# A change to a kernel

A Trainium2 kernel in Tile. Each change is traced through the code before it is run; then its result is given, and at the end why.

## The inputs

From the reference program:

~~~python
D_MODEL = 1024
BATCH = 1
SEQ = 512
DEPTH = 2
CHUNK = 64
N_MIXERS = 2
HEAD_SIZE = 64
N_HEADS = D_MODEL // HEAD_SIZE
D_FF = 4 * D_MODEL
CONV_WIDTH = 3
D_DECAY_LORA = 64
D_AAA_LORA = 64
D_MV_LORA = 32
D_GATE_LORA = 160
N_CONV_LAYERS = (DEPTH + 1) // 2
N_RWKV_LAYERS = DEPTH // 2
N_VRES = max(N_RWKV_LAYERS - 1, 0)
N_MOD = 6
NORM_EPS = 1e-6
GN_EPS = 64e-5
N_A_LAYERS = DEPTH // 2
N_B_LAYERS = DEPTH - N_A_LAYERS
GDN_HEADS = 8
GDN_DK = 128
GDN_DV = 128
GDN_KDIM = GDN_HEADS * GDN_DK
GDN_VDIM = GDN_HEADS * GDN_DV
QKV_DIM = 2 * GDN_KDIM + GDN_VDIM
GDN_PROJ_DIM = QKV_DIM + GDN_VDIM + 2 * GDN_HEADS
CONV_WIDTH_2 = 4
SB_HEADS = 8
SB_DH = D_MODEL // SB_HEADS
SB_DIM = SB_HEADS * SB_DH
Q_BLOCK = 128
D_FF_2 = -(-8 * D_MODEL // (3 * 256)) * 256
EPS = 1e-6
_drawn_inputs = setup_inputs
def setup_inputs(seed=0):
    out = dict(first_inputs(seed))
    for name, value in second_inputs(seed + 1).items():
        if name != "x":
            out[name + "_2"] = value
    return out
def setup_inputs(seed=0):
    import zlib
    import numpy as np
    out = dict(_drawn_inputs(seed))
    spreads = {}
    factors = {'rw_w1': 8.0,
     'rw_w2': 8.0,
     'rw_a0': 7.363,
     'rw_a1': 7.137,
     'rw_a2': 7.176,
     'rw_k_k': 2.97,
     'rw_ln_w': 7.011,
     'rw_ln_b': 8.0,
     'attn_norm_2': 5.245,
     'ffn_norm_2': 5.213,
     'gdn_o_gain_2': 8.0,
     'kv_norm_2': 24.507,
     'k_gain_2': 24.186,
     'sb_q_gain_2': 23.656}
    for name, (base, spread) in spreads.items():
        noise = np.random.default_rng([zlib.crc32(name.encode()), seed]).standard_normal(out[name].shape)
        drawn = base * np.exp(spread * noise) if base else spread * noise
        out[name] = __import__('jax').numpy.asarray(drawn.astype(out[name].dtype))
    for name, factor in factors.items():
        out[name] = (out[name] * factor).astype(out[name].dtype)
    return out
~~~

## The kernel

This version passes the check below. Parts that the changes do not touch are left out, as marked.

~~~python
from contextlib import ExitStack
import numpy as np
import concourse.bass as bass
import concourse.tile as tile
from concourse import mybir
from concourse._compat import with_exitstack
F32 = mybir.dt.float32
F32R = mybir.dt.float32r
AF = mybir.ActivationFunctionType
ALU = mybir.AluOpType
P = 128
S = 512
D = 1024
KD = 8
# ... lines 15 to 17 left out
def _vec_names():
# ... lines 19 to 23 left out
    for i in range(2):
        for j in range(6):
            names.append(f"ada_b{i}{j}")
# ... lines 27 to 31 left out
    names.append("cc")
    return names
VEC = {n: i * KD for i, n in enumerate(_vec_names())}
NVEC = len(VEC) * KD
VEC_OG = NVEC
VEC_KG = NVEC + 1
VEC_QG = NVEC + 2
NVEC += 3
CST = {}
# ... lines 41 to 48 stand in the diff
NCST = _c
def _consts():
    c = np.zeros((P, NCST), np.float32)
    i = np.arange(P)
    def put(n, a):
        o, w = CST[n]
        c[:, o:o + w] = a
    blk = (i[:, None] // 64) == (i[None, :] // 64)
    put("ident", np.eye(P))
    put("bd1", blk)
# ... lines 59 to 78 stand in the diff
    kt = k // P
    return np.ascontiguousarray(w.reshape(kt, P, m // bc, bc).transpose(2, 1, 0, 3)).reshape(m // bc, P, kt * bc)
def _cols(*ws, width=P):
    n = ws[0].shape[1] // width
    return np.concatenate([w[:, j * width:(j + 1) * width] for j in range(n) for w in ws], axis=1)
def _feat(v):
    return np.asarray(v).reshape(KD, P).T
def layout(I):
    I = {k: np.asarray(v) for k, v in I.items()}
    A = {}
    A["x"] = np.ascontiguousarray(I["x"][0].T.reshape(KD, P, S).transpose(1, 0, 2))
    vec = np.zeros((P, NVEC), np.float32)
    def put(n, v):
        vec[:, VEC[n]:VEC[n] + KD] = _feat(v)
    for i in range(2):
        for j in range(2):
            put(f"norm_g{i}{j}", I["norm_g"][i, j])
# ... lines 96 to 158 left out
NRAW = 4
NSPL = 2
PSB = {"mm": 2, "pA": 2, "pB": 2, "pC": 1, "pO": 1}
class Ctx:
    pass
class Kern:
    def __init__(self, ctx, tc, A, out):
        self.ctx, self.tc, self.nc, self.A, self.out = ctx, tc, tc.nc, A, out
        self.const = ctx.enter_context(tc.tile_pool(name="const", bufs=1))
        self.wp = ctx.enter_context(tc.tile_pool(name="wp", bufs=3))
        self.pp = ctx.enter_context(tc.tile_pool(name="pp", bufs=1, space=bass.MemoryType.PSUM))
# ... lines 170 to 183 left out
    def C(self, n):
        if n in self.fill:
            return self.fill[n][:, :]
        o, w = CST[n]
        return self.cst[:, o:o + w]
    def V(self, n, k=None):
        o = VEC[n]
        return self.vec[:, o:o + KD] if k is None else self.vec[:, o + k:o + k + 1]
    def phase(self, name):
        st = ExitStack()
        self.tmp = st.enter_context(self.tc.tile_pool(name="t" + name, bufs=2))
        return st
    def t(self, pool, tag, shape=(P, S), dt=F32, bufs=None):
        if tag in ("c0", "c1", "c2"):
            bufs = 1
        return pool.tile(list(shape), dt, tag=tag, name=tag, bufs=bufs)
    def ps(self, tag):
        return self.pp.tile([P, S], F32, tag=tag, name=tag, bufs=PSB[tag])
    def psa(self, tag="pA"):
        return self.ps("pA")
    def psm(self):
        return self.ps("mm")
    def wstream(self, src, kt=KD):
        nc = self.nc
        for ap in src:
            raw = self.t(self.wp, "raw", (P, KD, P), F32, NRAW)
            rv = raw[:, :kt, :]
            nc.sync.dma_start(rv, ap.rearrange("p (k c) -> p k c", k=kt))
            yield self.wsplit(rv, kt)
# ... lines 213 to 217 left out
    def mm(self, w, ahi, alo, ps=None, kt=KD, start=True, stop=True, msz=P):
# ... lines 219 to 231 left out
        ps = [self.psm(), self.psm()]
# ... lines 233 to 241 left out
        for _ in range(n - 2):
            yield self.mm(next(ws), ahi, alo)
    def pmul(self, out, a, b, op=ALU.mult):
        self.nc.gpsimd.tensor_tensor(out, a, b, op)
# ... lines 246 to 272 left out
        ps = self.psa("adaps")
        for q in range(2):
            nc.tensor.matmul(ps[:, q:q + 1], acc[:, q * P:(q + 1) * P], self.C("one"), start=True, stop=True)
# ... lines 276 to 278 left out
        for _ in range(n):
# ... lines 280 to 290 left out
    def rstd(self, ps, eps, out=None, scale=-0.5, tag="t1"):
        nc = self.nc
        l = self.t(self.tmp, tag)
        nc.scalar.activation(l, ps, AF.Ln, bias=self.C(eps))
        r = out if out is not None else self.t(self.tmp, "t2" if tag == "t1" else "c2")
        nc.scalar.activation(r, l, AF.Exp, scale=scale)
# ... lines 297 to 300 left out
        nc.scalar.activation(t, r, AF.Square, scale=float(np.sqrt(0.5)))
        nc.vector.scalar_tensor_tensor(t, ps, eps, t, ALU.add, ALU.mult)
        nc.vector.scalar_tensor_tensor(r, t, 1.5, r, ALU.subtract, ALU.mult, reverse0=True)
        return r
    def norm_rstd(self, out=None):
        ps = self.psa("normps")
        self.nc.tensor.matmul(ps, self.C("onesD"), self.ss, start=True, stop=True)
        return self.rstd(ps, "eps6", out)
    def modulated(self, pool, i, j, tag, keep=None):
        nc = self.nc
        r = self.norm_rstd()
        sh, sc = self.mod[i][3 * j], self.mod[i][3 * j + 1]
        G = self.t(self.tmp, "G", (P, KD))
# ... lines 314 to 330 left out
    def add_x(self, ps, m, gate=None, last=None):
# ... lines 332 to 338 left out
    def conv_mixer(self):
        nc, A = self.nc, self.A
        with self.phase("cv"), self.tc.tile_pool(name="cv", bufs=1) as pool:
# ... lines 342 to 344 left out
            U = [pool.tile([P, S + 2], F32, name=f"cu{i}") for i in range(2)]
# ... lines 346 to 374 left out
        ws = self.tiles(self.wstream([self.A[name][b] for b in range(8)]), 8, yh, yl)
# ... lines 376 to 378 left out
    def out_proj2(self, name, pool, tag, Y, gate=None):
        src = self.A[name]
# ... lines 381 to 387 left out
        raw = self.t(self.wp, "raw", (P, KD, P), F32, NRAW)
# ... lines 389 to 394 left out
    def mlp(self, i):
        nc, A = self.nc, self.A
        with self.phase("mlp"), self.tc.tile_pool(name="mlp", bufs=1) as pool:
# ... lines 398 to 411 left out
            def down(q, g):
                ws = self.wstream([A["mw2"][(i * 4 + q) * 8 + b] for b in range(8)])
                for m in range(KD):
                    ps = self.mm(next(ws), *g)
# ... lines 416 to 422 left out
                prev = cur
            down(3, prev)
    def table(self, after=None, name="natural_log_exp_and_others"):
        if after is None:
            self.nc.scalar.preload_act_table_set(name)
# ... lines 428 to 487 stand in the diff
                self.rwkv_proj(pool, scr, mr, nrm)
            yk = outer.enter_context(tc.tile_pool(name="ry", bufs=1))
            Y = [self.t(yk, f"y{k}") for k in range(KD)]
            with self.phase("rb"), tc.tile_pool(name="rb", bufs=1) as pool:
                self.table(self.last_act)
                omk = self.t(pool, "omk", (P, KD))
                nc.vector.tensor_scalar(omk, self.V("k_a"), -1.0, 1.0, ALU.mult, ALU.add)
# ... lines 495 to 508 stand in the diff
    def rwkv_proj(self, pool, scr, mr, nrm):
        nc, A = self.nc, self.A
        tt, stt, ts = nc.vector.tensor_tensor, nc.vector.scalar_tensor_tensor, nc.vector.tensor_scalar
        act = nc.scalar.activation
        def T(tag, shape=(P, S), bufs=1):
            return self.t(pool, tag, shape, F32, bufs)
        rr = self.norm_rstd()
        sh, scl = self.mod[1][0], self.mod[1][1]
        G = self.t(self.tmp, "G", (P, KD))
        stt(G, scl, 1.0, self.V("norm_g10"), ALU.add, ALU.mult)
# ... lines 519 to 521 left out
        def mixk(j, k, hi, lo):
            t = self.t(self.tmp, "t3")
            stt(t, xx[k], self.V(f"mu{j}", k), h[k][:, 1:], ALU.mult, ALU.add)
# ... lines 525 to 535 left out
        def lora(j, c0, ns, ps, start=True, stop=True):
            w = []
            for n in ns:
                raw = self.t(self.wp, "raw", (P, KD, P), F32, NRAW)[:, :, :n]
# ... lines 540 to 566 left out
        def w2(m, c0):
            raw = self.t(self.wp, "raw", (P, KD, P), F32, NRAW).rearrange("p k c -> p (k c)")[:, :256]
# ... lines 569 to 593 left out
        ws = self.tiles(self.wstream(wk), 8, *mr)
        for m in range(2):
            kout(m, next(ws))
        pw = self.ps("pB")
        lora(1, 0, (P,), (pw,), stop=False)
        kout(2, next(ws))
        lora(4, P, (P,), (pw,), start=False)
        kout(3, next(ws))
        Tw, Ta = small(AF.Tanh, pw[0:64, :]), small(AF.Copy, pw[64:P, :])
        pg, pg2 = self.ps("pB"), self.ps("pC")
# ... lines 604 to 616 left out
        for m in range(5, 8):
            lora2(2 * m - 10)
            lora2(2 * m - 9)
            kout(m, next(ws))
        lora2(6)
        lora2(7)
        with ExitStack() as es:
            for i in sig:
                es.enter_context(self.tc.issue_after(i.ins))
            self.last_act = act(nrm[:, :, :], nrm[:, :, :], AF.Sqrt)
        nc.vector.reciprocal(nrm[:, :, :], nrm[:, :, :])
        ws = self.tiles(self.wstream(wv), 8, *mv)
        mix(0, mr)
        for m in range(KD):
            t = self.t(self.tmp, "t2")
# ... lines 632 to 655 stand in the diff
            for k in range(KD):
                if k == 4 and m < KD - 1:
                    wq.append(next(ws))
                for j, (a, b) in enumerate(((hi, mr[0]), (hi, mr[1]), (lo, mr[0]))):
# ... lines 660 to 671 stand in the diff
            nc.scalar.copy(v3(nb), nrm[:, m, :][:, :, None].to_broadcast([P, 8, 64]))
            cs = T("cs", (P, 8, 65))
            nc.vector.tensor_tensor_scan(f2(cs), f2(one65), f2(lw), 0.0, ALU.mult, ALU.add)
            mid = T("mid", (P, 8))
            nc.vector.tensor_copy(mid, cs[:, :, 32])
            yield
            pn = self.psa()
            for c in range(4):
                nc.tensor.transpose(pn[:, c * P:(c + 1) * P], nb[:, c * P:(c + 1) * P], self.C("ident"))
            yield
# ... lines 682 to 712 stand in the diff
            yield
# ... lines 714 to 842 stand in the diff
            act(sq, yps, AF.Square)
            yield
            yield
            yield
            pv = self.psm()
            mmul(pv, self.C("bdm"), sq, start=True, stop=True)
            yield
            rr = self.rstd(pv, "epsg", tag="c1")
            yield
            yield
            yc = self.t(self.tmp, "c0")
            tt(yc, yps, rr, ALU.mult)
            act(yc, yc, AF.Identity, bias=self.V("ln_b", m), scale=self.V("ln_w", m))
            yield
            yield
            self.pmul(yc, yc, bov, ALU.add)
            yield
            yield
            self.pmul(Y[m], g, yc)
        tc = self.tc
        seen = len(nc.cur_bb.bb.instructions)
# ... lines 864 to 900 stand in the diff
                    p = last.get(i.engine)
                    if p is not None:
# ... lines 903 to 908 stand in the diff
                                                                   space=bass.MemoryType.DRAM) as dp:
            rb = self.t(pool, "rfin")
            self.norm_rstd(rb)
            fa = self.t(pool, "fa", (P, KD))
            nc.vector.tensor_tensor(fa, self.V("final_g"), self.V("attn_norm0"), ALU.mult)
            ah, al = self.gained(pool, lambda k: fa[:, k:k + 1], "a")
            for k in range(KD):
                nc.vector.scalar_tensor_tensor(self.x[k], self.x[k], self.V("final_g", k), rb, ALU.mult, ALU.mult)
                self.sumsq(k, k == 0)
            r12 = self.t(pool, "r12")
            self.norm_rstd(r12)
            nc.vector.tensor_tensor(r12, r12, rb, ALU.mult)
# ... lines 921 to 928 left out
            pt = self.psa("gt")
            for c in range(4):
                nc.tensor.matmul(pt[:, c * 16:(c + 1) * 16], ab[:, c * P:(c + 1) * P], self.C("ident")[:16, :16],
                                 start=True, stop=True)
            nat = self.t(pool, "gnat", (P, 4, 16))
            nc.scalar.copy(nat, pt[:, :64].rearrange("p (c h) -> p c h", c=4))
            beta = self.t(pool, "beta", (P, 4, 8))
            self.sigmoid(beta, nat[:, :, 0:8])
            hd = self.t(pool, "hd", (P, 16))
# ... lines 938 to 944 left out
            pt = self.psa("gt")
            gf = g.rearrange("p c h -> p (c h)")
            nc.tensor.matmul(pt[:, 0:32], self.C("tri_incl"), gf, start=True, stop=True)
            nc.tensor.matmul(pt[:, 32:64], self.C("ones1"), gf, start=True, stop=True)
            ngc = self.t(pool, "ngc", (P, 4, 8))
            gc = pt[:, 0:32].rearrange("p (c h) -> p c h", c=4)
            nc.scalar.activation(ngc, gc, AF.Copy, scale=-1.0)
            kdc = self.t(pool, "kdc", (P, 4, 8))
            nc.vector.tensor_tensor(kdc, pt[:, 32:64].rearrange("p (c h) -> p c h", c=4), ngc, ALU.add)
            nc.scalar.activation(kdc, kdc, AF.Exp)
            pr = self.psa("gr")
            for c in range(4):
                nc.tensor.matmul(pr[0:8, c * P:(c + 1) * P], g[:, c, :], self.C("tri_incl"), start=True, stop=True)
            gcr = self.t(pool, "gcr", (8, S))
            nc.scalar.copy(gcr, pr[0:8, :])
            ber = self.t(pool, "ber", (8, S))
            self.sigmoid(ber, ab[0:8, :])
            rows = dp.tile([2, 8, S], F32, name="rows")
            nc.sync.dma_start(rows[0], gcr)
# ... lines 964 to 969 stand in the diff
            pads = {t: [self.t(pool, f"pad{t}{i}", (P, S + 3)) for i in range(1)] for t in "qkv"}
            for t in "qkv":
# ... lines 972 to 978 stand in the diff
        e = self.t(pool, tag, shape)
        nc.scalar.activation(e, z, AF.Abs)
        nc.scalar.activation(e, e, AF.Exp, scale=-1.0)
        nc.scalar.activation(e, e, AF.Ln, bias=self.C("one"))
        nc.vector.scalar_tensor_tensor(out, z, 0.0, e, ALU.max, ALU.add)
        return e
    def sigmoid(self, e, c, eng=None):
        nc = self.nc
        n = e.shape[0]
        (eng or nc.gpsimd).tensor_scalar(e, c, -40.0, None, ALU.max)
        nc.scalar.activation(e, e, AF.Exp, scale=-1.0)
        nc.scalar.activation(e, e, AF.Ln, bias=self.C("one")[:n])
        nc.scalar.activation(e, e, AF.Exp, scale=-1.0)
    def silu(self, pool, c):
# ... lines 993 to 999 stand in the diff
            return self.t(pool, tag, shape, F32, bufs)
        def v3(a):
            return a.rearrange("p (c t) -> p c t", c=4)
        gcb, beb = T("gcb"), T("beb")
        nc.sync.dma_start(gcb, rows[0, hd:hd + 1, :].to_broadcast([P, S]))
        nc.sync.dma_start(beb, rows[1, hd:hd + 1, :].to_broadcast([P, S]))
        egb = T("egb", bufs=2)
        nc.scalar.activation(egb, gcb, AF.Exp)
        tt(v3(gcb), v3(gcb), self.C("addm")[:, None, :].to_broadcast([P, 4, P]), ALU.add)
        Dm = T("Dm")
        for c in range(4):
            nc.scalar.activation(Dm[:, c * P:(c + 1) * P], gcb[:, c * P:(c + 1) * P], AF.Exp,
                                 bias=ngc[:, c, hd:hd + 1])
        s = {}
        for t in "qkv":
            ps = self.mm(next(ws), ah, al)
# ... lines 1016 to 1023 left out
            if t != "v":
# ... lines 1025 to 1028 left out
                rr = self.rstd(pn, "eps6")
                stt(c, c, 128.0 ** -0.5 if t == "q" else 1.0, rr, ALU.mult, ALU.mult)
        ps = self.mm(next(ws), ah, al)
# ... lines 1032 to 1037 left out
        LT, At = T("LT"), T("At", bufs=2)
        pk, pq = self.psa("pk"), self.psa("pq")
        for c in range(4):
            sl = slice(c * P, (c + 1) * P)
            nc.tensor.matmul(pk[:, sl], k[:, sl], kb[:, sl], start=True, stop=True)
            nc.tensor.matmul(pq[:, sl], k[:, sl], q[:, sl], start=True, stop=True)
        tt(At, pq, Dm, ALU.mult)
        tt(v3(Dm), v3(Dm), self.C("strict")[:, None, :].to_broadcast([P, 4, P]), ALU.mult)
        stt(LT, pk, -1.0, Dm, ALU.mult, ALU.mult)
        pk, pv = self.psa("pkt"), self.psa("pvt")
        kd, bv = T("kd", bufs=2), T("bv", bufs=2)
        for c in range(4):
            sl = slice(c * P, (c + 1) * P)
            nc.tensor.transpose(pk[:, sl], k[:, sl], self.C("ident"))
            nc.tensor.transpose(pv[:, sl], v[:, sl], self.C("ident"))
        for c in range(4):
            sl = slice(c * P, (c + 1) * P)
            nc.scalar.activation(kd[:, sl], pk[:, sl], AF.Copy, scale=kdc[:, c, hd:hd + 1])
            nc.scalar.activation(bv[:, sl], pv[:, sl], AF.Copy, scale=beta[:, c, hd:hd + 1])
# ... lines 1057 to 1070 stand in the diff
            sl = slice(c * P, (c + 1) * P)
            pp = self.ps("pC")
            pr, pu, pS = pp[:, 0:P], pp[:, P:2 * P], pp[:, 2 * P:3 * P]
            if c > 0:
                nc.tensor.matmul(pr, ke[:, sl], Sst, start=True, stop=True)
                rhs = T("rhs", (P, P), 2)
                tt(rhs, bv[:, sl], pr, ALU.subtract)
            else:
                rhs = bv[:, sl]
            nc.tensor.matmul(pu, XT[:, c], rhs, start=True, stop=True)
            U = T("U", (P, P), 2)
            nc.scalar.copy(U, pu)
            if c < 3:
                nc.tensor.matmul(pS, kd[:, sl], U, start=True, stop=True)
                Sn = T("S", (P, P), 2)
# ... lines 1086 to 1100 left out
        rr = self.rstd(pn, "eps6", tag="c1")
        tt(o, o, rr, ALU.mult)
        stt(o, o, self.vec[:, VEC_OG:VEC_OG + 1], z, ALU.mult, ALU.mult)
    def ffn(self, i, last=False):
        nc, A = self.nc, self.A
        with self.phase("ffn"), self.tc.tile_pool(name="ffn", bufs=1) as pool:
            rb = self.t(pool, "rb")
            ah, al = self.gained(pool, lambda k: self.V(f"ffn_norm{i}", k), "a")
            self.norm_rstd(rb)
            ws = self.tiles(self.wstream([A["fgu"][i * 44 + b] for b in range(44)]), 44, ah, al)
            def up(n):
                hh, hl = self.acts(pool, "g", bufs=2)
                for m in range(n):
                    pg, pu = next(ws), next(ws)
# ... lines 1115 to 1126 left out
            def down(q, g):
                n = FCH[q][1]
                o = offs[i * 3 + q]
                src = A["fdn"][o:o + n * P * D].rearrange("(b p c) -> b p c", b=8, p=P)
# ... lines 1131 to 1144 left out
    def sb(self):
        nc, A, tc = self.nc, self.A, self.tc
        with self.phase("sb"), tc.tile_pool(name="sb", bufs=1) as pool:
# ... lines 1148 to 1156 left out
            O = [self.t(pool, f"o{k}") for k in range(KD)]
# ... lines 1158 to 1161 left out
    def sb_head(self, pool, h, ws, ka, qa, rb, qg, O):
        nc = self.nc
        tt, stt = nc.vector.tensor_tensor, nc.vector.scalar_tensor_tensor
        def T(tag, shape=(P, S), bufs=1):
            return self.t(pool, tag, shape, F32, bufs)
        def normed(ps, tag, gain):
# ... lines 1168 to 1173 left out
            rr = self.refine(self.rstd(pn, "eps6"), pn, 1e-6)
            stt(a, a, gain, rr, ALU.mult, ALU.mult)
            return a
        R = self.t
        k = normed(self.mm(next(ws), *ka), "sk", self.vec[:, VEC_KG:VEC_KG + 1])
        ps = self.mm(next(ws), *ka)
# ... lines 1180 to 1185 left out
            nc.tensor.transpose(pv[:, sl], v[:, sl], self.C("ident"))
# ... lines 1187 to 1195 left out
            pz = self.ps("pB")
# ... lines 1197 to 1230 left out
        on = (lambda n: phases is None or n in phases)
# ... lines 1232 to 1288 left out
~~~

## The check

Each version is built for the chip and then run in the instruction-level simulator with its race detector on. The run must end, and the outputs must be finite and agree with the reference within bounds. A version can fail by a data race, a semaphore race, a deadlock, NaN or inf, wrong values, a read of memory that it has not written, or a refusal by the build. The simulator fills memory that was never written with NaN and refuses most reads of bytes that still belong to an earlier tile. Tile gives a tile its slot at its first write; tiles of one tag take their slots in the order in which the code first writes them, while other ready work may be reordered; a deadlock over slots is found when the kernel is built.

## Change 1, to the kernel above

~~~diff
--- before.py
+++ after.py
@@ -41,8 +41,8 @@
 _c = 0
 for _n, _w in (
     ("ident", 128), ("bd1", 128), ("hsel", 2), ("bdc", 128), ("bdm", 128),
-    ("strict_bd", 128), ("incl_st", 64), ("addm", 128), ("strict", 128), ("tri_incl", 128), ("suffix", 128),
-    ("lv2", 128), ("lv4", 128), ("lv8", 128), ("lv16", 128), ("lv32", 128), ("id64", 64), ("lc1", 64),
+    ("ms", 128), ("addm", 128), ("strict", 128), ("tri_incl", 128), ("suffix", 128),
+    ("lv16", 64), ("lv32", 64),
     ):
     CST[_n] = (_c, _w)
     _c += _w
@@ -59,20 +59,15 @@
     put("hsel", blk[:, ::64])
     put("bdc", np.eye(P) - blk / 64.0)
     put("bdm", blk / 64.0)
-    put("strict_bd", blk & (i[:, None] < i[None, :]))
-    put("incl_st", (i[:, None] % 64) <= i[None, :64])
+    put("ms", np.concatenate([(i[:, None] % 64) < i[None, :64], (i[:, None] % 64) <= i[None, :64]], axis=1))
     put("addm", np.where(i[None, :] >= i[:, None], 0.0, NEG))
     put("strict", i[:, None] < i[None, :])
     put("tri_incl", i[:, None] <= i[None, :])
     put("suffix", i[:, None] > i[None, :])
-    for b in (1, 2, 4, 8, 16, 32):
-        same = (i[:, None] // (2 * b)) == (i[None, :] // (2 * b))
-        m = same & ((i[:, None] // b) % 2 == 1) & ((i[None, :] // b) % 2 == 0)
-        if b > 1:
-            put(f"lv{b}", m)
-        else:
-            put("lc1", m.T[:, :64] + m.T[:, 64:])
-    put("id64", np.eye(P)[:, :64] + np.eye(P)[:, 64:])
+    j = i[:64]
+    for b in (16, 32):
+        m = (j[:, None] // (2 * b) == j[None, :] // (2 * b)) & ((j[:, None] // b) % 2 == 1) & ((j[None, :] // b) % 2 == 0)
+        put(f"lv{b}", np.concatenate([m, m]))
     return c
 def _blocks(w, bc=P):
     k, m = w.shape
@@ -428,60 +423,96 @@
         else:
             with self.tc.issue_after(after.ins):
                 self.nc.scalar.preload_act_table_set(name)
-    def inv_steps(self, pool, L1, LT, LB, n, XF, top, bufs=2):
-        nc = self.nc
-        tt = nc.vector.tensor_tensor
-        X = self.t(pool, "ivX", (P, n, 64), bufs=bufs)
-        XT = self.t(pool, "ivXT", (P, n, 64), bufs=bufs)
+    def inv_scratch(self, dp, n, bufs=2):
+        nc = self.nc
+        sc = []
+        z = self.t(self.wp, "raw", (P, KD, P), F32, NRAW).rearrange("p k c -> p (k c)")[:64, :65]
+        nc.gpsimd.memset(z, 0.0)
+        for i in range(bufs):
+            d1 = dp.tile([n * 65 * 64], F32, name=f"ivd{i}")
+            d2 = dp.tile([n * 65 * 64], F32, name=f"ive{i}")
+            nc.sync.dma_start(d2[:].rearrange("(n p c) -> p n c", n=n, p=64), z[:, None, :].to_broadcast([64, n, 65]))
+            sc.append((d1, d2))
+        return sc
+    def inv_blocks(self, pool, sc, LT, n):
+        nc = self.nc
+        d1, d2 = sc
+        nm = 4 * n
+        def diag(d):
+            return d[:].rearrange("(u z) -> u z", z=1040)[:, 0:1024].rearrange("u (r k) -> u r k", k=64)[:, :, 0:16]
+        def full(d):
+            return d[:].rearrange("(c z) -> c z", z=65 * 64)[:, 0:4096].rearrange("c (p k) -> p c k", k=64)
+        two = isinstance(LT, list)
+        for i, L in enumerate(LT if two else [LT]):
+            nc.sync.dma_start(full(d1)[:, 4 * i:4 * i + 4] if two else full(d1), L)
+        M = self.t(pool, "ivM", (nm, 16, 16))
+        nc.sync.dma_start(M, diag(d1))
+        X16 = self.t(pool, "ivX16", (nm, 16, 16))
+        T16 = self.t(pool, "ivT16", (nm, 16, 16))
+        yield None
+        nc.gpsimd.memset(X16, 0.0)
+        nc.gpsimd.memset(X16.rearrange("p i j -> p (i j)")[:, 0:256:17], 1.0)
+        for j in range(15):
+            k = 15 - j
+            self.pmul(T16[:, :k, :j + 1], M[:, j, j + 1:][:, :, None].to_broadcast([nm, k, j + 1]),
+                      X16[:, j, :j + 1][:, None, :].to_broadcast([nm, k, j + 1]))
+            self.pmul(X16[:, j + 1:, :j + 1], X16[:, j + 1:, :j + 1], T16[:, :k, :j + 1], ALU.add)
+            yield None
+        nc.sync.dma_start(diag(d2), X16)
+        X = self.t(pool, "ivX", (P, 4, 64) if two else (64, n, 64))
+        if two:
+            for i in range(2):
+                nc.sync.dma_start(X[64 * i:64 * i + 64], full(d2)[:, 4 * i:4 * i + 4])
+        else:
+            nc.sync.dma_start(X, full(d2))
+        yield X
+    def inv128(self, pool, sc, LT, XF):
+        nc = self.nc
+        tt, mmul = nc.vector.tensor_tensor, nc.tensor.matmul
+        LO, HI = slice(0, 64), slice(64, P)
+        X = None
+        for X in self.inv_blocks(pool, sc, [LT[r, :, r] for r in (LO, HI)], 8):
+            pass
+        XT = self.t(pool, "ivXT", (P, 4, 64))
         def flip(o, i):
             nc.vector.transpose(o.rearrange("p n c -> p (n c)"), i.rearrange("p n c -> p (n c)"))
-        def halves(ps):
-            v = ps.rearrange("p (e n c) -> p e n c", e=2, n=n)
+        def bank():
+            v = self.ps("pB").rearrange("p (e n c) -> p e n c", e=2, n=4)
             return v[:, 0], v[:, 1]
-        self.pmul(XT, L1, self.C("id64")[:, None, :].to_broadcast([P, n, 64]), ALU.add)
-        flip(X, XT)
-        yield
-        yield
-        b = 2
-        while b <= 32:
-            pt, p2 = halves(self.ps("pB"))
-            msk = self.C(f"lv{b}").rearrange("p (h c) -> p h c", h=2)[:, None, :, :].to_broadcast([P, n, 2, 64])
-            T = self.t(pool, "ivT", (P, n, 2, 64))
-            for q in range(n):
-                nc.tensor.matmul(pt[:, q], LB[:, q], X[:, q], start=True, stop=True)
-            yield
-            tt(T, pt[:, :, None, :].to_broadcast([P, n, 2, 64]), msk, ALU.mult)
-            yield
-            for q in range(n):
-                nc.tensor.matmul(p2[:, q], T[:, q].rearrange("p h c -> p (h c)"), XT[:, q], start=True, stop=True)
-            yield
-            if b == 32 and top == 64:
-                p1, pe = halves(self.ps("pB"))
-                for q in range(n):
-                    nc.tensor.matmul(p1[0:64, q], XT[0:64, q], T[0:64, q, 0, :], start=True, stop=True)
-                tt(X[0:64], X[0:64], p1[0:64], ALU.add)
-            if b < 32:
+        flip(XT, X)
+        for b in (16, 32):
+            pt, p2 = bank()
+            for r in (LO, HI):
+                for q in range(4):
+                    mmul(pt[r, q], LT[r, q, r], X[r, q], start=True, stop=True)
+            Tm = self.t(pool, "ivT", (P, 4, 64))
+            tt(Tm, pt, self.C(f"lv{b}")[:, None, :].to_broadcast([P, 4, 64]), ALU.mult)
+            for r in (LO, HI):
+                for q in range(4):
+                    mmul(p2[r, q], Tm[r, q], XT[r, q], start=True, stop=True)
+            if b == 16:
                 tt(XT, XT, p2, ALU.add)
                 flip(X, XT)
             else:
-                for h in range(2):
-                    pr = slice(64 * h, 64 * h + 64)
-                    tt(XF[pr, :, pr], XT[pr], p2[pr], ALU.add)
-            yield
-            b *= 2
-        if top == 64:
-            for q in range(n):
-                nc.tensor.matmul(p1[64:P, q], LT[0:64, q, 64:P], X[0:64, q], start=True, stop=True)
-            nc.scalar.copy(X[64:P], p1[64:P])
-            for q in range(n):
-                nc.tensor.matmul(pe[0:64, q], X[64:P, q], XF[64:P, q, 64:P], start=True, stop=True)
-            nc.scalar.copy(XF[0:64, :, 64:P], pe[0:64])
+                p1, pe = bank()
+                for q in range(4):
+                    mmul(p1[LO, q], XT[LO, q], Tm[LO, q], start=True, stop=True)
+                tt(X[LO], X[LO], p1[LO], ALU.add)
+                for r in (HI, LO):
+                    tt(XF[r, :, r], XT[r], p2[r], ALU.add)
+        for q in range(4):
+            mmul(p1[HI, q], LT[LO, q, HI], X[LO, q], start=True, stop=True)
+        nc.scalar.copy(X[HI], p1[HI])
+        for q in range(4):
+            mmul(pe[LO, q], X[HI, q], XF[HI, q, HI], start=True, stop=True)
+        nc.scalar.copy(XF[LO, :, HI], pe[LO])
     def rwkv(self):
         nc, A, tc = self.nc, self.A, self.tc
         with ExitStack() as outer:
             dp = outer.enter_context(tc.tile_pool(name="rd", bufs=1, space=bass.MemoryType.DRAM))
             scr = {n: [dp.tile([P, S], F32, name=f"s{n}{m}") for m in range(KD)] for n in "kvwag"}
             keep = outer.enter_context(tc.tile_pool(name="rk", bufs=1))
+            sc = self.inv_scratch(dp, 8)
             nrm = self.t(keep, "nrm", (P, KD, 8))
             mr = self.acts(keep, "mr")
             with self.phase("ra"), tc.tile_pool(name="ra", bufs=1) as pool:
@@ -495,14 +526,7 @@
                 one65 = self.t(pool, "one65", (P, 8, 65))
                 nc.gpsimd.memset(one65, 1.0)
                 nc.gpsimd.memset(one65[:, :, 0:1], 0.0)
-                bds, q = {}, 0
-                for n in ("A", "B", "K", "V", "NB", "NK", "X", "S", "U"):
-                    bds[n] = [self.t(pool, f"bd{n}{i}", (P, 1 if n in "SU" else 4, 2, 64))
-                              for i in range(1 if n in "BK" else 2)]
-                    for z in bds[n]:
-                        (nc.vector if q % 2 else nc.gpsimd).memset(z, 0.0)
-                        q += 1
-                self.wkv(pool, self.wstream([A["rkv"][b] for b in range(8)]), mr, scr, bds, nrm, omk, one65, Y)
+                self.wkv(pool, self.wstream([A["rkv"][b] for b in range(8)]), mr, scr, sc, nrm, omk, one65, Y)
                 self.sqtag = "c0"
                 self.out_proj2("rwo", keep, "mr", Y, self.mod[1][2])
                 self.sqtag = "t0"
@@ -632,24 +656,22 @@
             nc.scalar.copy(t, next(ws))
             nc.sync.dma_start(scr["v"][m], t)
             gate2(m)
-    def wkv(self, pool, ws, mr, scr, bds, nrm, omk, one65, Y):
+    def wkv(self, pool, ws, mr, scr, sc, nrm, omk, one65, Y):
         nc = self.nc
         tt, stt, ts = nc.vector.tensor_tensor, nc.vector.scalar_tensor_tensor, nc.vector.tensor_scalar
         act, mmul = nc.scalar.activation, nc.tensor.matmul
         DEC = float(np.exp(-0.5))
         pr, un, wq = {}, {}, [next(ws)]
+        LO, HI = slice(0, 64), slice(64, P)
+        half = (LO, HI)
         def T(tag, shape=(P, S), bufs=1):
             return self.t(pool, tag, shape, F32, bufs)
         def v3(t):
             return t.rearrange("p (c t) -> p c t", c=8)
         def f2(t):
             return t.rearrange("p c t -> p (c t)")
-        def diag(u, n, src):
-            z = bds[n][u % len(bds[n])]
-            for h in range(2):
-                p = slice(64 * h, 64 * h + 64)
-                (nc.scalar.copy if h else nc.vector.tensor_copy)(z[p, :, h, :], src[p])
-            return z.rearrange("p c h t -> p c (h t)")
+        def hc(t):
+            return t.rearrange("p (n c) -> p n c", c=64)
         def proj(m):
             hi, lo = wq.pop()
             ps = pr[m, "r"] = self.psm()
@@ -660,12 +682,14 @@
                     mmul(ps, a[:, k, :], b[k], start=k == 0 and j == 0, stop=k == KD - 1 and j == 2)
                     yield
         def factors(m):
-            k, a, v = T("ldk"), T("lda", bufs=2), T("ldv", bufs=2)
+            k, a, v = T("ldk"), T("lda"), T("ldv", bufs=2)
             lw = T("ldw", (P, 8, 65))
             nc.gpsimd.memset(lw[:, :, 0:1], 0.0)
             nc.sync.dma_start(lw[:, :, 1:65], v3(scr["w"][m][:]))
             for t, n in ((k, "k"), (a, "a"), (v, "v")):
                 nc.sync.dma_start(t, scr[n][m])
+            yield
+            yield
             yield
             yield
             nb = T("nb")
@@ -682,31 +706,34 @@
             self.pmul(cs, cs, mid[:, :, None].to_broadcast([P, 8, 65]), ALU.subtract)
             kk = nb
             stt(kk, k, self.V("k_k", m), pn, ALU.mult, ALU.mult)
-            k2 = T("k2", bufs=2)
+            k2 = T("k2")
             act(k2, a, AF.Identity, scale=self.V("k_a", m), bias=omk[:, m:m + 1])
             yield
             yield
             self.pmul(k2, k2, k)
-            fc = T("fc", (P, 8), 2)
+            fc, fe = T("fc", (P, 8)), T("fe", (64, 2, 8), 3)
             tt(fc[:, 0:7], cs[:, 0:7, 64], cs[:, 1:8, 0], ALU.subtract)
             ep = lw
             act(ep, cs, AF.Exp, scale=-DEC)
             yield
             yield
             em = cs[:, :, 1:65]
-            act(fc[:, 0:7], fc[:, 0:7], AF.Exp, scale=-DEC)
             act(em, em, AF.Exp, scale=DEC)
+            for h in range(2):
+                act(fe[:, h, 0:7], fc[half[h], 0:7], AF.Exp, scale=-DEC)
             self.pmul(a, kk, a)
-            ar = T("ar", (P, 8, 2, 64), 2)
+            ar, bk = T("ar", (P, 8, 2, 64), 2), T("bk", (P, 8, 2, 64), 2)
             stt(ar[:, :, 0, :], v3(kk), -1.0, ep[:, :, 0:64], ALU.mult, ALU.mult)
             yield
             yield
-            self.pmul(v3(a), v3(a), em)
-            r = T("rr")
+            self.pmul(bk[:, :, 0, :], v3(a), em)
+            yield
+            yield
+            r = nb
             nc.scalar.copy(r, pr.pop((m, "r")))
-            yield
-            yield
+            self.pmul(bk[:, :, 1, :], v3(k2), em)
             tt(ar[:, :, 1, :], v3(r), ep[:, :, 1:65], ALU.mult)
+            pr[m] = bk, v, ar, fe
             yield
             yield
             stt(r, r, self.V("r_k", m), k2, ALU.mult, ALU.mult)
@@ -714,129 +741,135 @@
             pb = self.psa("pb")
             mmul(pb, self.C("bd1"), r, start=True, stop=True)
             yield
-            self.pmul(v3(k2), v3(k2), em)
-            bov = T("bov", bufs=2)
+            bov = pr[m, "o"] = T("bov", bufs=3)
             tt(bov, pb, v, ALU.mult)
-            pr[m] = a, k2, v, ar, fc, bov
-            yield
-            yield
-            yield from gram(2 * m, a, k2, ar)
-            for _ in range(8):
-                yield
-            yield from gram(2 * m + 1, a, k2, ar)
-        def gram(u, a, k2, ar):
-            c4 = slice(4 * (u % 2), 4 * (u % 2) + 4)
-            sbd4 = self.C("strict_bd").rearrange("p (h t) -> p h t", h=2)[:, None, :, :].to_broadcast([P, 4, 2, 64])
-            inc4 = self.C("incl_st")[:, None, :].to_broadcast([P, 4, 64])
-            LT, MakT = T("LT", (P, 4, P), 2), T("MakT", (P, 4, P), 3)
-            MrbT, MrkT = T("MrbT", (P, 4, 64), 3), T("MrkT", (P, 4, 64), 3)
-            L1 = T("L1", (P, 4, 64), 2)
-            for n, src, dA, dR in (("B", a, LT, MrbT), ("K", k2, MakT, MrkT)):
-                z = diag(u, n, v3(src)[:, c4, :])
-                yield
-                pg = self.psa("pg")
+            yield
+        def gram(u):
+            bk, ar = pr[u // 2][0], pr[u // 2][2]
+            c0 = 4 * (u % 2)
+            LB, G = T("LB", (64, 8, 2, 64), 3), T("G", (P, 8, 2, 64), 3)
+            un[u] = LB, G
+            pg = [None, None]
+            yield
+            for h in range(3):
+                if h < 2:
+                    pg[h] = self.psa("pg")
+                    for c in range(4):
+                        mmul(pg[h][:, c * P:(c + 1) * P], bk[half[h], c0 + c].rearrange("p a t -> p (a t)"),
+                             ar[half[h], c0 + c].rearrange("p a t -> p (a t)"), start=True, stop=True)
+                yield
+                if h < 2:
+                    ms = self.C("ms")[:, None, :].to_broadcast([P, 4, P])
+                    for o, r in ((LB, LO), (G, HI)):
+                        tt(o[r, 4 * h:4 * h + 4].rearrange("p c a t -> p c (a t)"),
+                           pg[h][r].rearrange("p (c x) -> p c x", c=4), ms[r], ALU.mult)
+                yield
+        def blocks(u):
+            un[u, "q"] = self.inv_blocks(pool, sc[u % 2], un[u][0][:, :, 0, :], 8)
+            for X in un[u, "q"]:
+                if X is not None:
+                    un[u, "X"] = X
+                yield
+        def inverse(u):
+            LB, X = un[u][0], un[u, "X"]
+            XT, XF = T("ivXT", (64, 8, 64)), T("XF", (64, 8, 64), 2)
+            un[u, "XF"] = XF
+            nc.vector.transpose(f2(XT), f2(X))
+            yield
+            yield
+            for b in (16, 32):
+                pt = hc(self.ps("pB"))
+                for q in range(8):
+                    mmul(pt[LO, q], LB[:, q, 0, :], X[:, q], start=True, stop=True)
+                yield
+                Tm = T("ivT", (64, 8, 64))
+                tt(Tm, pt[LO], self.C(f"lv{b}")[LO, None, :].to_broadcast([64, 8, 64]), ALU.mult)
+                yield
+                p2 = hc(self.ps("pB"))
+                for q in range(8):
+                    mmul(p2[LO, q], Tm[:, q], XT[:, q], start=True, stop=True)
+                yield
+                if b == 16:
+                    tt(XT, XT, p2[LO], ALU.add)
+                    nc.vector.transpose(f2(X), f2(XT))
+                else:
+                    tt(XF, XT, p2[LO], ALU.add)
+                yield
+        def copies(u):
+            bk, v, ar = pr[u // 2][:3]
+            G = un[u][1]
+            c0 = 4 * (u % 2)
+            for h in range(2):
+                nc.scalar.copy(G[LO, 4 * h:4 * h + 4], ar[half[h], c0:c0 + 4])
+                yield
+                yield
+            NN = un[u, "N"] = T("NN", (P, 8, 64), 2)
+            UV, SV = un[u, "UV"], un[u, "SV"] = T("UV", (P, 8, 64), 2), T("SV", (P, 8, 64), 2)
+            yield
+            pt = [hc(self.psa("pt")) for _ in range(2)]
+            for h in range(2):
                 for c in range(4):
-                    mmul(pg[:, c * P:(c + 1) * P], z[:, c], ar[:, c4][:, c].rearrange("p a t -> p (a t)"),
+                    nc.tensor.transpose(pt[h][:, c], bk[half[h], c0 + c].rearrange("p a t -> p (a t)"),
+                                        self.C("ident")[half[h], half[h]])
+                    mmul(pt[h][HI, 4 + c], v3(v)[half[h], c0 + c], self.C("bdc")[half[h], half[h]],
                          start=True, stop=True)
-                yield
-                p4 = pg.rearrange("p (c a t) -> p c a t", c=4, a=2)
-                if n == "B":
-                    tt(L1, p4[:, :, 0, :], self.C("lc1")[:, None, :].to_broadcast([P, 4, 64]), ALU.mult)
-                tt(dA.rearrange("p c (h t) -> p c h t", h=2), p4[:, :, 0:1, :].to_broadcast([P, 4, 2, 64]), sbd4,
-                   ALU.mult)
-                tt(dR, p4[:, :, 1, :], inc4, ALU.mult)
-                yield
-                yield
-            un[u] = LT, L1, MakT, MrbT, MrkT
-        def inverse(u):
-            LT, L1 = un[u][:2]
-            XF = bds["X"][u % 2].rearrange("p c h t -> p c (h t)")
-            yield from self.inv_steps(pool, L1, LT, LT, 4, XF, 32, 1)
-        def copies(u):
-            a, k2, v, ar = pr[u // 2][:4]
-            un[u, "A"] = diag(u, "A", ar[:, 4 * (u % 2):4 * (u % 2) + 4, 0, :])
-            V = un[u, "V"] = T("V", (P, 4, 64), 2)
-            yield
-            for src, n in ((a, "NB"), (k2, "NK"), (v, "V")):
-                pt = self.psa("pt")
-                z = bds[n][u % 2]
-                for c in range(2):
-                    o, i = pt[:, c * P:(c + 1) * P], src[:, (2 * (u % 2) + c) * P:(2 * (u % 2) + c + 1) * P]
-                    if n == "V":
-                        mmul(o, i, self.C("bdc"), start=True, stop=True)
-                    else:
-                        nc.tensor.transpose(o, i, self.C("ident"))
-                yield
-                p4 = pt[:, 0:256].rearrange("p (c h f) -> p c h f", c=2, h=2)
-                for e in range(2):
-                    for h in range(2):
-                        p, pe = slice(64 * h, 64 * h + 64), p4[64 * e:64 * e + 64, :, h, :]
-                        nc.scalar.copy(z[p, e::2, h, :], pe)
-                        if n == "V":
-                            nc.scalar.copy(V[p, e::2, :], pe)
-                yield
+            yield
+            for h in range(2):
+                c4 = slice(4 * h, 4 * h + 4)
+                nc.scalar.copy(NN[:, c4], pt[h][:, 0:4])
+                nc.scalar.copy(UV[HI, c4], pt[h][HI, 4:8])
+                nc.scalar.copy(SV[HI, c4], pt[h][HI, 4:8])
                 yield
                 yield
         def chain(u):
-            MakT, MrbT, MrkT = un[u][2:]
-            ar, fc = pr[u // 2][3:5]
-            V, A = un[u, "V"], un[u, "A"]
-            XF, VB, NB, NK = (bds[n][u % 2].rearrange("p c h t -> p c (h t)") for n in ("X", "V", "NB", "NK"))
+            LB, G = un[u]
+            NN, UV, SV, XF = un[u, "N"], un[u, "UV"], un[u, "SV"], un[u, "XF"]
+            fe = pr[u // 2][3]
             if u % 2 == 0:
                 pr["y", u // 2] = self.ps("pO")
-                pr["S"] = None
             yps = pr["y", u // 2]
             late = []
             for c in range(4):
                 cg = 4 * (u % 2) + c
                 pp = self.ps("pC")
-                pr1, pu, pS = pp[:, 0:64], pp[:, 64:P], pp[:, P:P + 64]
-                if cg > 0:
-                    S0, S0b = pr["S"]
-                    mmul(pr1, A[:, c], S0, start=True, stop=False)
-                mmul(pr1, MakT[:, c], V[:, c], start=cg == 0, stop=True)
-                yield
-                rhs = T("rhs", (P, 64), 2)
+                pr1, pu, pS = (hc(pp[LO, i * P:(i + 1) * P]) for i in range(3))
+                K = slice(0, P) if cg else HI
+                for h in range(2):
+                    mmul(pr1[:, h], G[K, 4 * h + c, 0, :], SV[K, 4 * h + c, :], start=True, stop=True)
+                yield
+                rhs = T("rhs", (64, 2, 64), 2)
                 nc.scalar.copy(rhs, pr1)
                 yield
-                mmul(pu, XF[:, c], rhs, start=True, stop=True)
-                yield
-                U, Ub = T("U", (P, 64), 2), bds["U"][cg % 2][:, 0]
-                nc.vector.tensor_copy(U, pu)
                 for h in range(2):
-                    nc.scalar.copy(Ub[64 * h:64 * h + 64, h], pu[64 * h:64 * h + 64])
-                f = fc[:, cg:cg + 1]
-                if 0 < cg < 7:
-                    Sf = T("Sf", (P, 64))
-                    act(Sf, S0, AF.Copy, scale=f)
+                    mmul(pu[:, h], XF[:, 4 * h + c], rhs[:, h], start=True, stop=True)
+                yield
+                nc.vector.tensor_copy(UV[LO, c::4, :], pu)
                 yield
                 if cg < 7:
-                    mmul(pS, NK[:, c], V[:, c], start=True, stop=False)
-                    mmul(pS, NB[:, c], U, start=False, stop=True)
-                def out(c=c, cg=cg, Ub=Ub, S0b=S0b if cg else None):
-                    yo = yps[:, cg * 64:(cg + 1) * 64]
-                    mmul(yo, VB[:, c], MrkT[:, c], start=True, stop=False)
-                    if cg > 0:
-                        mmul(yo, S0b, ar[:, cg, 1, :], start=False, stop=False)
-                    mmul(yo, Ub.rearrange("p h t -> p (h t)"), MrbT[:, c], start=False, stop=True)
+                    for h in range(2):
+                        mmul(pS[:, h], NN[:, 4 * h + c], UV[:, 4 * h + c], start=True, stop=True)
+                def out(c=c, cg=cg, K=K):
+                    for h in range(2):
+                        yo = yps[half[h], cg * 64:(cg + 1) * 64]
+                        mmul(yo, SV[K, 4 * h + c, :], G[K, 4 * h + c, 1, :], start=True, stop=False)
+                        mmul(yo, UV[LO, 4 * h + c, :], LB[:, 4 * h + c, 1, :], start=False, stop=True)
                 late.append(out)
                 if cg > 0:
                     while late:
                         late.pop(0)()
                 yield
                 if cg < 7:
-                    Sn = T("S", (P, 64), 2)
+                    f = fe[:, :, cg:cg + 1].to_broadcast([64, 2, 64])
+                    Sn = SV[LO, c + 1::4, :] if c < 3 else un[u + 1, "SV"][LO, 0::4, :]
                     if cg > 0:
-                        stt(Sn, pS, f, Sf, ALU.mult, ALU.add)
+                        Sa = T("Sa", (64, 2, 64))
+                        tt(Sa, pS, SV[LO, c::4, :], ALU.add)
+                        tt(Sn, Sa, f, ALU.mult)
                     else:
-                        ts(Sn, pS, f, None, ALU.mult)
-                    Snb = bds["S"][cg % 2][:, 0]
-                    for h in range(2):
-                        nc.scalar.copy(Snb[64 * h:64 * h + 64, h], Sn[64 * h:64 * h + 64])
-                    pr["S"] = Sn, Snb.rearrange("p h t -> p (h t)")
+                        tt(Sn, pS, f, ALU.mult)
                 yield
         def norm(m):
-            yps, bov = pr["y", m], pr[m][5]
+            yps, bov = pr["y", m], pr[m, "o"]
             g = T("ldg")
             nc.sync.dma_start(g, scr["g"][m])
             sq = self.t(self.tmp, "c1")
@@ -864,37 +897,34 @@
         last = {}
         engines = (nc.tensor.engine, nc.vector.engine, nc.scalar.engine, nc.gpsimd.engine)
         nosync = mybir.DependencyInfo(mybir.DependencyClass.NoSync, mybir.DependencyReason.DATA)
-        def step(g):
-            if g is None:
-                return None
-            return g if next(g, self) is not self else None
-        NU = 2 * KD
         W = 12
-        G = C = K = I = R = N = None
-        projs = [proj(m) for m in range(KD)]
-        for s in range(-2 * W - 5 - 24, NU * W + 8):
-            u, o = s // W, s % W
-            if o == 0:
-                C = chain(u) if 0 <= u < NU else None
-                K = copies(u + 1) if 0 <= u + 1 < NU else None
-                I = inverse(u + 1) if 0 <= u + 1 < NU else None
-                if u % 2 == 0 and u >= 2:
-                    N = norm(u // 2 - 1)
-            if (s + 29) % 24 == 0 and 0 <= (s + 29) // 24 < KD:
-                G = factors((s + 29) // 24)
-            I = step(I)
-            C = step(C)
-            N = step(N)
-            G = step(G)
-            K = step(K)
-            I = step(I)
-            C = step(C)
-            K = step(K)
-            N = step(N)
-            G = step(G)
-            if (s + 49) % 24 == 0 and 0 <= (s + 49) // 24 < KD:
-                R = projs[(s + 49) // 24]
-            R = step(R)
+        plan = {}
+        def at(slot, kind, g):
+            plan.setdefault(slot, []).append((kind, g))
+        for u in range(2 * KD):
+            at(W * u, "C", chain(u))
+            at(W * u - 7, "I", inverse(u))
+            at(W * u - 11, "K", copies(u))
+            at(W * u - 26, "G", gram(u))
+            at(W * u - 23, "Q", blocks(u))
+        for m in range(KD):
+            at(2 * W * m - 37, "F", factors(m))
+            at(2 * W * m - 55, "R", proj(m))
+            at(2 * W * (m + 1), "N", norm(m))
+        live = []
+        def step(kinds, n=1):
+            for kind in kinds:
+                for e in [e for e in live if e[0] == kind]:
+                    for _ in range(n):
+                        if next(e[1], self) is self:
+                            live.remove(e)
+                            break
+        for s in range(min(plan), 2 * KD * W + 10):
+            live.extend(plan.get(s, []))
+            step("IC")
+            step("NGFKIC")
+            step("Q", 3)
+            step("KNGFR")
             ins = nc.cur_bb.bb.instructions
             for i in ins[seen:]:
                 if i.engine in engines:
@@ -903,6 +933,7 @@
                         tc.add_manual_dep(i, p, nosync, reason="slot order")
                     last[i.engine] = i.name
             seen = len(ins)
+        assert not live
     def gdn(self):
         nc, A, tc = self.nc, self.A, self.tc
         with self.phase("gd"), tc.tile_pool(name="gd", bufs=1) as pool, tc.tile_pool(name="gdd", bufs=1,
@@ -964,6 +995,7 @@
             nc.sync.dma_start(rows[1], ber)
             O = [self.t(pool, f"o{k}") for k in range(KD)]
             ws = self.wstream([A["gin"][b] for b in range(32)])
+            sc = self.inv_scratch(dp, 8)
             xf = [self.t(pool, f"xf{i}", (P, 4, P)) for i in range(2)]
             for z in xf:
                 nc.gpsimd.memset(z, 0.0)
@@ -972,7 +1004,7 @@
                 for pdt in pads[t]:
                     nc.gpsimd.memset(pdt[:, 0:3], 0.0)
             for hd_ in range(8):
-                self.gdn_head(pool, hd_, ws, ah, al, r12, pads, rows, xf[hd_ % 2], beta, ngc, kdc, O)
+                self.gdn_head(pool, hd_, ws, ah, al, r12, pads, rows, sc[hd_ % 2], xf[hd_ % 2], beta, ngc, kdc, O)
             self.out_proj2("gout", pool, "a", O)
     def softplus(self, out, z, pool, tag, shape, zlin=None):
         nc = self.nc
@@ -993,7 +1025,7 @@
         e = self.t(self.tmp, "t2")
         self.sigmoid(e, c)
         self.nc.vector.tensor_tensor(c, c, e, ALU.mult)
-    def gdn_head(self, pool, hd, ws, ah, al, r12, pads, rows, XT, beta, ngc, kdc, O):
+    def gdn_head(self, pool, hd, ws, ah, al, r12, pads, rows, sc, XT, beta, ngc, kdc, O):
         nc = self.nc
         tt, stt, ts = nc.vector.tensor_tensor, nc.vector.scalar_tensor_tensor, nc.vector.tensor_scalar
         def T(tag, shape=(P, S), bufs=1):
@@ -1057,14 +1089,7 @@
         tt(q, q, egb, ALU.mult)
         ke = T("ke", bufs=2)
         tt(ke, kb, egb, ALU.mult)
-        LB = T("LB", (P, 4, P))
-        self.pmul(LB, v3(LT), self.C("bd1")[:, None, :].to_broadcast([P, 4, P]))
-        L1 = T("L1", (P, 4, 64))
-        for h in range(2):
-            pr = slice(64 * h, 64 * h + 64)
-            tt(L1[pr], v3(LT)[pr, :, pr], self.C("lc1")[pr, None, :].to_broadcast([64, 4, 64]), ALU.mult)
-        for _ in self.inv_steps(pool, L1, v3(LT), LB, 4, XT, 64):
-            pass
+        self.inv128(pool, sc, v3(LT), XT)
         po = self.ps("pO")
         Sst = None
         for c in range(4):
~~~

### Trace

1. Hunks in order.
- CST/_consts: drops strict_bd, incl_st, lv2, lv4, lv8, id64, lc1; adds `ms` (128); lv16, lv32 become 64 wide.
- `inv_steps` becomes `inv_scratch`, `inv_blocks`, `inv128`: DRAM ivd/ive, SBUF ivM, ivX16, ivT16, ivX, ivXT, ivT, PSUM pB.
- rwkv: `bds` becomes `sc`.
- wkv factors: `lda`, `k2`, `fc` one slot, new `fe`, `bk`, `bov` three, `r = nb`.
- wkv gram, blocks, inverse, copies, chain: tags LB, G, NN, UV, SV, XF, Sa; banks pA, pB, pC, pO.
- Driver: `plan`, `live`, `step`.
- gdn, gdn_head: sc passed, LB and L1 dropped, `inv128` called.

2. DRAM views. `d1` holds n·65·64 = 33280 floats at n=8. `full` is (c, 4160) cut to 4096, so address 4160c+64p+k. `diag` uses z=1040 = 16·64+16, so block u=3 of c=0 starts at 3120 = row 48, column 48; its last element is 3120+960+15 = 4095, inside the written 4096. 33280/1040 = 32 = `nm`. Only written floats of d1 are read.

3. d2 is read in full by X; who writes the off-diagonal? `nc.sync.dma_start(d2[:].rearrange("(n p c) -> p n c", n=n, p=64), z...)` writes 8·64·65 = 33280 zeros, all of it. Later writes touch diagonal blocks only. The zero source is memset on `raw[:64,:65]` first. No NaN route.

4. Block inverse. M[k,r] = N[r,k]. Trip j=0: k=15, rows 1..15 of column 0 gain N[i,0]·X[0,0]. j=7: k=8, X row 7 is final since j=0..6 were added. j=14: k=1, row 15 gains. `0:256:17` gives 16 ones. The result is X = (I−N)^-1, lower. Both operands and output sit on partitions 0..31 of GpSimd in SBUF: legal.

5. Merge. The Trainium skill's VectorE page says the transpose acts on 32×32 blocks only. At b=16, X is zero outside 16-blocks, so blockwise transposing is exact; `flip(X, XT)` after b=16 works on 32-diagonal data, also exact. pt = N·X, the mask keeps (odd, even), p2 = (X·Tm)ᵀ. At b=32, `XF` takes XT+p2. In `inv128`, p1[LO] = X·Tm completes X[LO]; p1[HI] = N21·X1, pe = (X2·N21·X1)ᵀ into `XF[LO, :, HI]`. The lower-left of xf keeps its memset zero. The formula holds.

6. gram. `bkᵀ·ar` gives rows LO = b, HI = k; columns 0 = a, 1 = r. `ms` is strict then inclusive, modulo 64 in rows, so LB[...,0] is the old LT, LB[...,1] the old MrbT, G[HI] the old MakT and MrkT. G[LO] comes from `nc.scalar.copy(G[LO, ...], ar[half[h], c0:c0 + 4])`. Each VectorE op here has one SBUF input, so no two-quadrant pair arises.

7. chain values. cg=0: K=HI, so SV[LO] of column 0 and 4, unwritten for even u, is not read; `Sn = pS·f` goes to SV[LO,1::4], columns 1 and 5. cg=1: K=0:128 reads them; Sa = pS+S, times f: equals old pS·f + S·f. cg=3: Sn goes to un[u+1,"SV"][LO,0::4]; copies(u+1) began at slot 12u+1, so the name exists. cg=7: skipped. `fe` columns 0..6 are written, cg<7 read. UV[HI], SV[HI] come from copies, UV[LO] from `tensor_copy`. All bytes have writers.

8. Slots in time, two steps per slot. factors(m) starts 24m−37; pr[m] is set in step 15, slot −30; gram(2m) starts −26. proj(m) runs −55..−32 at one step a slot, before the copy in −30. gram(u): LB/G written at 12u−25 and −24; blocks at −23 reads after. copies ends near 12u−6, inverse writes XF at step 10, slot 12u−3; chain starts 12u. No read precedes its writer.

9. Tightest slot: G and LB, three buffers. G(u+3) is first written by gram step 3 at slot 12u+11, in `step("NGFKIC")`. The last read of G(u) is chain(u) step 23, c=3 `out`, in `step("IC")` of the same slot: earlier. No cycle.

10. ivX has one buffer. ivX(u+1) is first written by DMA at step 17 of blocks(u+1), three a slot: slot 12u−6. inverse(u) reads ivX(u) still at step 7, slot 12u−4. Does this lock? The DMA is on sync, which the `engines` tuple leaves out of the slot-order edges; the release waits for all accessors, and nothing in slots −6..−4 consumes ivX(u+1) (first at 12u+5). The DMA merely waits.

11. PSUM tags. pA modulo 12: gram slots 10..0, pn 1..2, copies 3..5, pb 7..8; never over two. pO: yps(m) is first written at 24m+5, norm(m−1) reads its last at 24m+3. pC: next pr1 follows Sn. mm: two proj tiles overlap in slots 17–18 mod 24, norm's pv near 1. Nothing deadlocks. norm(7) starts at 192 and ends by 198, the range reaches 201, so `assert not live` holds.

12. Row tiles. For cg=0, `yo` gets SV[HI]·G[HI] (rows 64..127), then UV[LO]·LB (rows 0..63), both into the same bank and quadrants. The PSUM page states that different row tiles may not write one bank × quadrant at once, and queue order alone does not part them. Nothing waits between the two. On hardware this is a hazard; whether the simulator's detector reports two TensorE writes that queue order separates is not shown. Elsewhere opposite row tiles go to different banks (pg, pt), different quadrants (inv128) or have a copy between (pr1 then pu via rhs).

13. Space: bds (26 KiB), the gram masks and duplicates go; bk, LB, G, NN, UV, SV come at a similar size; the total cannot be formed.

14. Weighing: algebra, writers and slots close. The riskiest new access is the cg=0 accumulation of step 12, an open hardware hazard whose detection is uncertain; next is single-buffered ivX, closed by `engines` omitting sync. The forecast is a pass, with a PSUM conflict as the main alternative.

Verdict before the run: it passes the check (chance of passing: 66 in 100).

### Result

The version failed with a data race.

~~~text
PsumBankConflict: PSUM bank conflict (core 0): PE WRITE(pO_6347) and the earlier PE WRITE(pO_6347) both use PSUM bank 7, partitions 0-31, and nothing orders them: the earlier instruction is PE instruction #3150 and engine PE is only synchronized with PE instructions through #3146. PSUM collision: two Tensor Engine matmuls from different row tiles (stationary operands at SBUF partitions 64 and 0, tiling mode 64x64) write the same PSUM bank quadrant (partitions 0-63 and 0-63) without ordering. The PE array runs different row tiles of one tiling mode concurrently; on trn2 this is NRT error 1004 (PSUM_COLLISION) at 4 or more fp32 columns per matmul and silently wrong sums at 1-2 columns.
Prior Instruction I-6434 :  PE Matmult out=[dt.float32@pO_6347_set:[[512, 64], [1, 64]]] in=[dt.float32@G_6069_set+65600:[[1024, 64], [1, 64]], dt.float32@SV_6213_set+32768:[[512, 64], [1, 64]]] start_tensor_calc=True stop_tensor_calc=False tile_size=(64, 64) tile_position=(64, 0) 
Current Instruction I-6435 :  PE Matmult out=[dt.float32@pO_6347_set:[[512, 64], [1, 64]]] in=[dt.float32@LB_6068_set+64:[[1024, 64], [1, 64]], dt.float32@UV_6212_set:[[512, 64], [1, 64]]] start_tensor_calc=False stop_tensor_calc=True tile_size=(64, 64) tile_position=(0, 0) 
~~~

## Trying a fix

Step 12 found this fault. I-6434 is its `SV[HI]`·`G[HI]` product at tile_position (64, 0), and I-6435 is the `UV[LO]`·`LB` product at (0, 0), both into pO_6347 on bank 7. PE is synchronized only through #3146, short of #3150. Both products need row start 0.

~~~diff
--- before.py
+++ after.py
@@ -806,4 +806,6 @@
             NN = un[u, "N"] = T("NN", (P, 8, 64), 2)
             UV, SV = un[u, "UV"], un[u, "SV"] = T("UV", (P, 8, 64), 2), T("SV", (P, 8, 64), 2)
+            if u % 2 == 0:
+                nc.gpsimd.memset(SV[LO, 0::4, :], 0.0)
             yield
             pt = [hc(self.psa("pt")) for _ in range(2)]
@@ -834,5 +836,5 @@
                 pp = self.ps("pC")
                 pr1, pu, pS = (hc(pp[LO, i * P:(i + 1) * P]) for i in range(3))
-                K = slice(0, P) if cg else HI
+                K = slice(0, P)
                 for h in range(2):
                     mmul(pr1[:, h], G[K, 4 * h + c, 0, :], SV[K, 4 * h + c, :], start=True, stop=True)
~~~

Every SV·G product now covers all 128 rows, as cg > 0 already did. The zeros add nothing, and `G[LO]` is finite. The memset at slot 12u−9 follows the last use of SV(u−2) at 12u−13, so no slot cycle appears, and no space is added. The remaining risk is the sequence of a 128-row and then a 64-row product in one bank, or another fault hidden by the early stop. Chance of passing: 77 in 100.

The patched version passed the check.

The run confirms that the 64x64 pair at rows 64 and 0 is gone and that no further fault shows, though not on a chip. It cures the fault and gives up only the half-height contraction for cg = 0, at the price of a memset per even u. "Both products need row start 0" is too strong: a wait between them would also order the writes.

## Why change 1 failed

The Trainium skill's PSUM page gives the deciding rule: different row tiles may not write one bank × quadrant at once, and ordering them is left to software. In the earlier kernel `chain` contracted full 128-row block-diagonal operands, so no such pair arose. The page measures this collision on a chip, so the failing version would be harmed there too: each product writes 64 columns of `yo`.

The trace in hindsight. Step 12 reached the exact pair and then let it go: "whether the simulator's detector reports two TensorE writes that queue order separates is not shown". The check runs a race detector, and the page that the step cites leaves this ordering to software. Step 14 then forecast a pass over a hazard that nothing in the code closes.

Step 12 is also loose on `inv128`, which it clears by "different quadrants": `p1[LO]` from row tile 0 and `pe[LO]` from row tile 64 share a bank and quadrants, since `bank()` halves one tile. Data orders them: `pe` needs `X[HI]`, copied from `p1[HI]`, which needs `X[LO]` after its add of `p1[LO]`. That place is safe, for a reason the step did not give. Step 7 rightly noted that cg = 0 does not read `SV[LO]`, without linking that to the row tile; the patched version zeroes those columns.

To carry over. When a change cuts matmul contractions to partition halves, list the row tile of every matmul that writes one bank and quadrant, accumulating or not; two such writes from different row tiles of one tiling mode, with neither a data dependency nor another wait to order them, can collide, even on one queue.
